# A change to a kernel

A Trainium2 kernel in Tile. Each change is traced through the code before it is run; then its result is given, and at the end why.

## The inputs

From the reference program:

~~~python
D_MODEL = 1024
BATCH = 1
SEQ = 2048
DEPTH = 1
GRID_W = 64
MEM_TOKENS = 256
MLSTM_HEADS = 4
MLSTM_QK_DIM = 64
MLSTM_V_DIM = 128
MLSTM_CHUNK = 64
MLSTM_CONV = 5
NA_HEADS = 8
NA_HEAD_DIM = 32
NA_WIN_ROWS = 8
NA_WIN_COLS = 16
MEM_HEADS = 4
MEM_HEAD_DIM = 64
N_BRANCH = 3
D_FF = 4 * D_MODEL
EPS = 1e-6
MLSTM_QK_W = MLSTM_HEADS * MLSTM_QK_DIM
MLSTM_V_W = MLSTM_HEADS * MLSTM_V_DIM
NA_W = NA_HEADS * NA_HEAD_DIM
MEM_W = MEM_HEADS * MEM_HEAD_DIM
IN_SPLITS = (2 * MLSTM_QK_W, MLSTM_V_W, MLSTM_V_W, 2 * MLSTM_HEADS, 2 * MLSTM_HEADS,
             3 * NA_W, MEM_W, N_BRANCH * D_MODEL)
D_IN = sum(IN_SPLITS)
kernel_name = 'hybrid_mlstm_natten_memxattn_block'
_drawn_inputs = setup_inputs
def setup_inputs(seed: int = 0) -> dict:
    key = jax.random.key(seed)
    ks = jax.random.split(key, 24)
    nrm = lambda k, shape, scale: jax.random.normal(k, shape, jnp.float32) * scale
    gain = lambda k, shape: 1.0 + 0.1 * jax.random.normal(k, shape, jnp.float32)
    L = DEPTH
    f_bias = (jnp.linspace(3.0, 6.0, MLSTM_HEADS, dtype=jnp.float32)[None, None, :]
              + nrm(ks[8], (L, 2, MLSTM_HEADS), 0.1))
    return {
        'x': nrm(ks[0], (BATCH, SEQ, D_MODEL), 1.0),
        'mem': nrm(ks[1], (BATCH, MEM_TOKENS, D_MODEL), 1.0),
        'g_mix': gain(ks[2], (L, D_MODEL)),
        'w_in': nrm(ks[3], (L, D_MODEL, D_IN), D_MODEL ** -0.5),
        'conv_w': nrm(ks[4], (L, MLSTM_CONV, 2 * MLSTM_QK_W), MLSTM_CONV ** -0.5),
        'conv_b': nrm(ks[5], (L, 2 * MLSTM_QK_W), 0.02),
        'b_igate': nrm(ks[6], (L, 2, MLSTM_HEADS), 0.1),
        'b_fgate': f_bias,
        'g_mlstm': gain(ks[7], (L, MLSTM_V_W)),
        'w_proj_mlstm': nrm(ks[9], (L, MLSTM_V_W, D_MODEL), MLSTM_V_W ** -0.5),
        'g_na_q': gain(ks[10], (L, NA_HEAD_DIM)),
        'g_na_k': gain(ks[11], (L, NA_HEAD_DIM)),
        'rpb': nrm(ks[12], (L, NA_HEADS, 2 * NA_WIN_ROWS - 1, 2 * NA_WIN_COLS - 1), 0.1),
        'w_proj_na': nrm(ks[13], (L, NA_W, D_MODEL), NA_W ** -0.5),
        'g_mem': gain(ks[14], (L, D_MODEL)),
        'w_mem_kv': nrm(ks[15], (L, D_MODEL, 2 * MEM_W), D_MODEL ** -0.5),
        'g_mem_q': gain(ks[16], (L, MEM_HEAD_DIM)),
        'g_mem_k': gain(ks[17], (L, MEM_HEAD_DIM)),
        'w_proj_mem': nrm(ks[18], (L, MEM_W, D_MODEL), MEM_W ** -0.5),
        'w_out': nrm(ks[19], (L, D_MODEL, D_MODEL), D_MODEL ** -0.5),
        'g_ffn': gain(ks[20], (L, D_MODEL)),
        'w_up': nrm(ks[21], (L, D_MODEL, D_FF), D_MODEL ** -0.5),
        'w_down': nrm(ks[22], (L, D_FF, D_MODEL), D_FF ** -0.5),
    }
def setup_inputs(seed=0):
    import zlib
    import numpy as np
    out = dict(_drawn_inputs(seed))
    spreads = {}
    factors = {'conv_b': 32.004,
     'b_igate': 64.0,
     'g_na_q': 6.629,
     'g_na_k': 6.582,
     'rpb': 28.737,
     'g_mem': 6.754,
     'g_mem_q': 8.0,
     'g_mem_k': 8.0,
     'g_mlstm': 7.255}
    for name, (base, spread) in spreads.items():
        noise = np.random.default_rng([zlib.crc32(name.encode()), seed]).standard_normal(out[name].shape)
        drawn = base * np.exp(spread * noise) if base else spread * noise
        out[name] = __import__('jax').numpy.asarray(drawn.astype(out[name].dtype))
    for name, factor in factors.items():
        out[name] = (out[name] * factor).astype(out[name].dtype)
    return out
~~~

## The kernel

This version passes the check below. Parts that the changes do not touch are left out, as marked.

~~~python
import numpy as np
import concourse.bass as bass
from concourse import mybir
F32 = mybir.dt.float32
F32R = mybir.dt.float32r
BF16 = mybir.dt.bfloat16
AF = mybir.ActivationFunctionType
ALU = mybir.AluOpType
AX = mybir.AxisListType
PSUM = bass.MemoryType.PSUM
DRAM = bass.MemoryType.DRAM
D = 1024
S = 2048
TB = 512
NB = S // TB
EPS = 1e-6
# ... lines 17 to 28 stand in the diff
    def ps(self, tag, shape=(128, 512)):
        self.n += 1
# ... lines 31 to 45 stand in the diff
        self.n += 1
        raw = self.p_w.tile([128, 2, 512], F32, name=f"wr_{self.n}", tag="wraw", bufs=2)
        nc.sync.dma_start(raw, src.rearrange("(k p) n -> p k n", p=128))
        w = self.p_w.tile([128, 2, 2, 512], F32R, name=f"ws_{self.n}", tag="wsp", bufs=6)
# ... lines 50 to 57 stand in the diff
        mm(out, lhs[0], rhs[1], start=False, stop=False)
        mm(out, lhs[1], rhs[0], start=False, stop=last)
    def run(self):
        tc = self.tc
        with tc.tile_pool(name="c", bufs=1) as self.p_c, \
             tc.tile_pool(name="dr", bufs=1, space=DRAM) as self.p_d, \
             tc.tile_pool(name="ps", bufs=1, space=PSUM) as self.p_ps_, \
             tc.tile_pool(name="w", bufs=1) as self.p_w, \
             tc.tile_pool(name="s2", bufs=14) as self.p_s2:
# ... lines 67 to 69 left out
            with tc.tile_pool(name="h", bufs=1) as self.p_h:
# ... lines 71 to 73 left out
                with tc.tile_pool(name="ml", bufs=1) as self.p_ml:
# ... lines 75 to 81 left out
    def debug(self):
        for k, ap in self.a.items():
            if k.startswith("dbg_"):
                src = self.scr[k[4:]]
                if isinstance(src, list):
# ... lines 87 to 90 left out
    def consts(self):
        nc, a = self.nc, self.a
        ct = lambda name, shape, dt=F32: self.p_c.tile(shape, dt, name=name)
        self.ident = ct("ident", [128, 128])
# ... lines 95 to 101 stand in the diff
    def scratch(self):
        d = lambda name, shape, dt=F32: self.p_d.tile(shape, dt, name=name)
        self.scr = dict(
            qk=d("s_qk", [128, 4, S]),
            v=[d(f"s_v{b}", [TB, 512]) for b in range(NB)],
            og=[d(f"s_o{b}", [TB, 512]) for b in range(NB)],
            gate=[d(f"s_g{b}", [24, 128, TB]) for b in range(NB)],
            qs=d("s_qs", [96, 8, 2, 8, 128]),
            ks=d("s_ks", [96, 8, S]),
            vna=d("s_vna", [S, 256]),
            hf=[d(f"s_hf{c}", [128, 512]) for c in range(S // 128)],
            hna=d("s_hna", [128, 2, 2, S]),
            hmem=d("s_hmem", [128, 2, 2, S]),
            x2=[d(f"s_x2{b}", [TB, D]) for b in range(NB)],
            ig=d("s_ig", [8, S]),
# ... lines 117 to 135 stand in the diff
        for t, src in enumerate(srcs):
            xt = src()
            ss = self.small(1)
# ... lines 139 to 142 left out
            nc.vector.scalar_tensor_tensor(xh, xt, r, gbc, ALU.mult, ALU.mult)
            for g in range(2):
                p = self.ps("tr", (128, 4, 128))
# ... lines 146 to 150 left out
                nc.scalar.activation(hi, p, AF.Copy)
                nc.vector.tensor_tensor(lo, p, hi.bitcast(F32), ALU.subtract)
# ... lines 153 to 159 left out
    def phase_1(self):
# ... lines 161 to 180 left out
        nc.vector.tensor_scalar(self.gna[:, 0:1], gna[:, 0:1], 32 ** -0.5, None, ALU.mult)
        nc.vector.tensor_copy(self.gna[:, 1:2], gna[:, 1:2])
        self.mem_setup()
        for b in range(NB):
            self.block_a(b)
        self.drain()
    def wsrc(self, w, c0, rows=range(4)):
        return [w[q * 256:(q + 1) * 256, c0:c0 + 512] for q in rows]
    def lhs_tok(self, hT, k, t):
        sl = slice(t * 128, (t + 1) * 128)
        return hT[:, 0, k, sl], hT[:, 1, k, sl]
    def tok_group(self, lhsT, w, t):
        p = self.ps("mm")
        for k in range(8):
            wq, kk = w[k // 2], k % 2
            self.mm3(p, self.lhs_tok(lhsT, k, t), (wq[:, 0, kk], wq[:, 1, kk]), k == 0, k == 7)
        return p
    def ch_group(self, w, c, rhs, ks=range(8)):
        p = self.ps("mm")
        cs = slice(c * 128, (c + 1) * 128)
        for k in ks:
            wq, kk = w[k // 2], k % 2
            self.mm3(p, (wq[:, 0, kk, cs], wq[:, 1, kk, cs]), (rhs[:, 0, k], rhs[:, 1, k]), k == ks[0], k == ks[-1])
        return p
    def block_a(self, b):
# ... lines 206 to 220 stand in the diff
        s = self.s2([128, 512])
# ... lines 222 to 280 stand in the diff
        last = b == NB - 1
        n = TB + 2 if last else TB
        self.n += 1
        z = self.p_a.tile([128, TB + 6], F32, name=f"cz_{self.n}", tag="cz", bufs=2)
        nc.vector.tensor_copy(z[:, 0:4], self.halo[:, c])
        nc.scalar.activation(z[:, 4:4 + TB], p, AF.Copy)
# ... lines 287 to 291 left out
        nc.vector.tensor_scalar(y, z[:, 0:n], self.cw[:, c, 0:1], self.cw[:, c, 5:6], ALU.mult, ALU.add)
        for k in range(1, 5):
            nc.vector.scalar_tensor_tensor(y, z[:, k:k + n], self.cw[:, c, k:k + 1], y, ALU.mult, ALU.add)
        th = self.p_a.tile([128, TB + 2], F32, name=f"ct_{self.n}", tag="cy", bufs=3)[:, :n]
        nc.scalar.activation(th, y, AF.Tanh, scale=8.0 if c < 2 else 1.0)
        nc.vector.scalar_tensor_tensor(y, th, 1.0, y, ALU.add, ALU.mult)
        j0 = 2 if b == 0 else 0
        t0 = b * TB - 2
        nc.sync.dma_start(self.scr["qk"][:, c, t0 + j0:t0 + n], y[:, j0:n])
    def ml_consts(self):
        nc, p = self.nc, self.p_ml
        t = lambda name, shape, dt=F32: p.tile(shape, dt, name=name)
        self.mask = []
        for d in range(2):
# ... lines 306 to 310 left out
            self.mask.append(m)
# ... lines 312 to 319 left out
                                pattern=[[-1, 4], [0, 128]], channel_multiplier=1)
        self.ep = t("ep", [4, 2, 2, 64])
        nc.vector.memset(self.ep, 0.0)
# ... lines 323 to 341 stand in the diff
        self.gml = t("gml", [128, 512])
# ... lines 343 to 349 stand in the diff
        nc = self.nc
        view = lambda ap: ap.rearrange("r (s t) -> (r s) t", t=128)
        f, e, u, l = [self.s2([128, 128]) for _ in range(4)]
        nc.sync.dma_start(f, view(self.scr["fg"]))
        nc.scalar.activation(e, f, AF.Abs)
        nc.scalar.activation(e, e, AF.Exp, scale=-1.0)
        nc.vector.tensor_scalar(u, e, 1.0, None, ALU.add)
        nc.scalar.activation(l, u, AF.Ln)
        nc.vector.scalar_tensor_tensor(u, u, -1.0, e, ALU.add, ALU.subtract)
        nc.scalar.activation(e, l, AF.Exp, scale=-1.0)
        nc.vector.tensor_tensor(u, u, e, ALU.mult)
        nc.vector.tensor_tensor(l, l, u, ALU.subtract)
        nc.vector.scalar_tensor_tensor(l, f, 0.0, l, ALU.min, ALU.subtract)
# ... lines 363 to 389 stand in the diff
        else:
# ... lines 391 to 419 stand in the diff
        first = c == (0 if d == 0 else 15)
        final = c == (15 if d == 0 else 0)
        tl = 127 if d == 0 else 0
# ... lines 423 to 432 stand in the diff
        pd = self.ps("mx", (128, 4, 128))
        nc.tensor.matmul(pd, R["at"][:, cs], rd, start=True, stop=False)
        nc.tensor.matmul(pd, self.identb, self.mask[d], start=False, stop=True)
        de = self.s2([128, 4, 128])
        nc.scalar.activation(de, pd, AF.Exp)
        pt = self.s2([128, 4, 128])
        par = lambda x, i: x.rearrange("p (a b) t -> p a b t", b=2)[:, :, i]
        for i in range(2):
            psc = self.ps("mx", (128, 2, 128))
            hp = slice(i * 64, i * 64 + 64)
            for j in range(2):
                nc.tensor.matmul(psc[:, j], qk[hp, 2 + j], qk[hp, j], start=True, stop=True)
            nc.vector.tensor_tensor(par(pt, i), psc, par(de, i), ALU.mult)
        yield
        if not final:
# ... lines 448 to 458 stand in the diff
        for h in range(4):
            hp = slice((h % 2) * 64, (h % 2) * 64 + 64)
            o = pn[h % 2][:, h // 2]
            nc.tensor.matmul(o, pt[:, h], v1[:, h], start=True, stop=first)
            if not first:
                nc.tensor.matmul(o, qw[hp, h // 2], C[hp, h // 2], start=False, stop=True)
        if not final:
            pu = self.ps("mx", (128, 2, 129))
            for h in range(4):
                hp = slice((h % 2) * 64, (h % 2) * 64 + 64)
                nc.tensor.matmul(pu[hp, h // 2], kw[:, h], v1[:, h], start=True, stop=True)
            Cn = self.row("C%d" % d, (128, 2, 129))
            for j in range(2):
# ... lines 472 to 478 stand in the diff
        for j in range(2):
            nc.scalar.activation(den[:, j::2], pn[j][:, :, 128], AF.Abs)
        nc.vector.tensor_tensor(den, den, R["em"][:, cc], ALU.max)
        rec = self.small(4)
        nc.vector.reciprocal(rec, den)
        h = self.s2([128, 4, 128])
# ... lines 485 to 491 stand in the diff
        yield
        hf = self.s2([128, 4, 128])
        nc.sync.dma_start(hf, self.scr["hf"][c].rearrange("t (h e) -> t h e", h=4))
        og = self.s2([128, 512])
        nc.sync.dma_start(og, self.scr["og"][b][cs])
        nc.vector.tensor_tensor(h, h, hf, ALU.add)
        nc.gpsimd.tensor_tensor(hf, h, h, ALU.mult)
        ss = self.small(4)
        nc.vector.tensor_reduce(ss, hf, AX.X, ALU.add)
        rs = self.rstd(ss, 128)
        nc.vector.scalar_tensor_tensor(og, og, 1.0, self.gml, ALU.add, ALU.mult)
        nc.vector.tensor_tensor(h, h, rs.unsqueeze(2).to_broadcast([128, 4, 128]), ALU.mult)
        h2 = h.rearrange("p a b -> p (a b)")
        nc.vector.tensor_tensor(h2, h2, og, ALU.mult)
        yield
# ... lines 507 to 514 stand in the diff
        z = self.s2([128, 16, 32])
        nc.scalar.activation(z.rearrange("p a b -> p (a b)"), p, AF.Copy)
        sq = self.s2([128, 16, 32])
        nc.gpsimd.tensor_tensor(sq, z, z, ALU.mult)
        ss = self.small(16)
        nc.vector.tensor_reduce(ss, sq, AX.X, ALU.add)
        r = self.rstd(ss, 32)
        yield
        t0 = b * TB + t * 128
        for qk in range(2):
            for hg in range(2):
                i0 = qk * 8 + hg * 4
                zn = self.p_a.tile([128, 4, 3, 32], F32, name=f"zn{self.n}_{i0}_{t}_{b}", tag="zn", bufs=2)
                for h in range(4):
                    i = i0 + h
                    nc.vector.tensor_scalar(zn[:, h], z[:, i].unsqueeze(1).to_broadcast([128, 3, 32]), r[:, i:i + 1], None, ALU.mult)
                pt = self.ps("tr", (128, 4, 128))
                for h in range(4):
                    nc.tensor.transpose(pt[0:96, h], zn[:, h].rearrange("p a b -> p (a b)"), self.ident)
                st = self.s2([128, 512], F32R)
                g = self.gna[:, qk:qk + 1]
                lo = slice(64, 96) if qk == 0 else slice(32, 64)
                if qk == 0:
                    for half in range(2):
                        sv = st[:, half * 256:(half + 1) * 256].rearrange("p (a c) -> p a c", c=32)
                        pv = pt.rearrange("p h (r c) -> p (h r) c", c=64)[:, :, half * 32:half * 32 + 32]
                        nc.scalar.activation(sv[0:96], pv[0:96], AF.Copy, scale=g)
                        nc.vector.scalar_tensor_tensor(sv[lo], pv[lo], g[lo], sv[lo].bitcast(F32), ALU.mult, ALU.subtract)
                        dst = self.scr["qs"][:, 2 * b + t // 2, half, hg * 4:hg * 4 + 4, (t % 2) * 64:(t % 2) * 64 + 64]
                        nc.sync.dma_start(dst, sv[0:96].rearrange("p (h r) c -> p h (r c)", r=2).bitcast(F32))
                else:
                    sv = st.rearrange("p (h t) -> p h t", h=4)
                    nc.scalar.activation(sv[0:96], pt[0:96], AF.Copy, scale=g)
                    nc.vector.scalar_tensor_tensor(sv[lo], pt[lo], g[lo], sv[lo].bitcast(F32), ALU.mult, ALU.subtract)
                    nc.sync.dma_start(self.scr["ks"][:, hg * 4:hg * 4 + 4, t0:t0 + 128], sv[0:96].bitcast(F32))
            yield
    def na_group(self, g):
# ... lines 552 to 557 left out
        for hg in range(2):
# ... lines 559 to 564 left out
            for half in range(2):
# ... lines 566 to 578 left out
                for h in range(4):
                    psc = self.ps("mx")
# ... lines 581 to 583 left out
                    mx = self.small(1)
                    nc.vector.tensor_tensor_reduce(sb[:, :nk], psc[:, :nk], bias[:, h, :nk], -1.0, 3e38, ALU.add, ALU.min, mx)
                    sm = self.small(1)
                    nc.scalar.activation(sb[:, :nk], sb[:, :nk], AF.Exp, scale=-1.0, bias=mx, accum_out=sm)
                    rs = self.small(1)
# ... lines 589 to 602 left out
                    pts.append(pt)
                    yield
                po = self.ps("mx")[:, 0:128]
                for j, (r0, n) in enumerate(kts):
# ... lines 607 to 609 left out
                hv = ho.rearrange("p l (r c) -> p l r c", c=64)[:, :, :, half * 32:half * 32 + 32]
                pv = po.rearrange("p (r c) -> p r c", c=32)
                nc.scalar.activation(hv[:, 0], pv, AF.Copy)
                nc.vector.tensor_tensor(hv[:, 1], pv, hv[:, 0].bitcast(F32), ALU.subtract)
                yield
            nc.sync.dma_start(self.scr["hna"][:, :, hg, g * 256:(g + 1) * 256], ho.bitcast(F32))
    def mem_setup(self):
# ... lines 617 to 620 left out
        nc.vector.tensor_scalar(self.gmqk[:, 0:1], gq[:, 0:1], 0.125, None, ALU.mult)
        nc.vector.tensor_copy(self.gmqk[:, 1:2], gq[:, 1:2])
        self.mk1 = p_a.tile([128, 4, 256], F32R, name="mk1")
        self.mklo = p_a.tile([64, 4, 256], F32R, name="mklo")
        self.mv = p_a.tile([128, 2, 256], F32, name="mv")
# ... lines 626 to 632 stand in the diff
            nc.scalar.activation(z, p, AF.Copy)
            nc.vector.tensor_copy(self.mv[:, t], z[:, 256:512])
            pt = self.mem_norm(z[:, 0:256])
            hi = self.mk1[:, :, t * 128:(t + 1) * 128]
            nc.scalar.activation(hi, pt, AF.Copy, scale=self.gmqk[:, 1:2])
            nc.vector.scalar_tensor_tensor(self.mklo[:, :, t * 128:(t + 1) * 128], pt[0:64], self.gmqk[0:64, 1:2],
                                           hi[0:64].bitcast(F32), ALU.mult, ALU.subtract)
    def mem_norm(self, z):
        nc = self.nc
        z4 = z.rearrange("p (h e) -> p h e", h=4)
        sq = self.s2([128, 4, 64])
        nc.gpsimd.tensor_tensor(sq, z4, z4, ALU.mult)
        ss = self.small(4)
        nc.vector.tensor_reduce(ss, sq, AX.X, ALU.add)
        r = self.rstd(ss, 64)
        zn = self.s2([128, 4, 2, 64])
        for h in range(4):
            nc.vector.tensor_scalar(zn[:, h], z4[:, h].unsqueeze(1).to_broadcast([128, 2, 64]), r[:, h:h + 1], None, ALU.mult)
        pt = self.ps("tr", (128, 4, 128))
# ... lines 652 to 654 left out
    def mem_unit(self, b, t, z):
        nc = self.nc
        pt = self.mem_norm(z[:, 256:512])
        q = self.s2([128, 4, 128], F32R)
        g = self.gmqk[:, 0:1]
        nc.scalar.activation(q, pt, AF.Copy, scale=g)
        nc.vector.scalar_tensor_tensor(q[64:128], pt[64:128], g[64:128], q[64:128].bitcast(F32), ALU.mult, ALU.subtract)
        yield
        ptp = []
        for hp in range(2):
            psc = self.ps("mx", (128, 2, 256))
            for j in range(2):
                h = 2 * hp + j
                nc.tensor.matmul(psc[:, j], q[:, h], self.mk1[:, h], start=True, stop=False)
                nc.tensor.matmul(psc[:, j], q[0:64, h], self.mklo[:, h], start=False, stop=True)
            nm = self.small(2)
            nc.vector.tensor_reduce(nm, psc, AX.X, ALU.max, negate=True)
            sm = self.small(2)
            e = self.s2([128, 2, 256])
            for j in range(2):
                nc.scalar.activation(e[:, j], psc[:, j], AF.Exp, bias=nm[:, j:j + 1], accum_out=sm[:, j:j + 1])
            rs = self.small(2)
            nc.vector.reciprocal(rs, sm)
            for j in range(2):
                nc.vector.tensor_scalar(e[:, j], e[:, j], rs[:, j:j + 1], None, ALU.mult)
            tp = self.ps("tr", (128, 4, 128))
            for j in range(2):
                for kt in range(2):
                    nc.tensor.transpose(tp[:, 2 * j + kt], e[:, j, kt * 128:(kt + 1) * 128], self.ident)
            pT = self.s2([128, 4, 128])
            nc.scalar.activation(pT, tp, AF.Copy)
            ptp.append(pT)
            yield
        po = self.ps("mx", (128, 4, 128))
        for hp in range(2):
            for kt in range(2):
                for j in range(2):
                    h = 2 * hp + j
                    nc.tensor.matmul(po[j * 64:(j + 1) * 64, hp], self.mv[:, kt, h * 64:(h + 1) * 64], ptp[hp][:, 2 * j + kt],
                                     start=kt == 0, stop=kt == 1, tile_position=(0, j * 64))
        ho = self.s2([128, 2, 2, 128], F32R)
        nc.scalar.activation(ho[:, 0], po[:, 0:2], AF.Copy)
        nc.vector.tensor_tensor(ho[:, 1], po[:, 0:2], ho[:, 0].bitcast(F32), ALU.subtract)
        t0 = b * TB + t * 128
        nc.sync.dma_start(self.scr["hmem"][:, :, :, t0:t0 + 128], ho.bitcast(F32))
        yield
    def phase_3(self):
        for b in reversed(range(NB)):
            self.block_b1(b)
    def block_b1(self, b):
        nc, a = self.nc, self.a
        mix = self.p_b.tile([128, 2, 8, TB], F32R, name=f"mix{b}", tag="mix", bufs=2)
        ts = slice(b * TB, (b + 1) * TB)
        nc.sync.dma_start(mix[:, :, 0:4].bitcast(F32), self.scr["hm"][b])
        for l in range(2):
            nc.sync.dma_start(mix[:, l, 4:6].bitcast(F32), self.scr["hna"][:, l, :, ts])
            nc.sync.dma_start(mix[:, l, 6:8].bitcast(F32), self.scr["hmem"][:, l, :, ts])
# ... lines 712 to 720 stand in the diff
                for br in range(3):
                    g = self.s2([128, 512])
                    nc.sync.dma_start(g, self.scr["gate"][b][br * 8 + n])
                    p = self.ch_group(w, cc, mix, kr[br])
                    nc.vector.scalar_tensor_tensor(g, g, 1.0, p, ALU.add, ALU.mult)
                    if acc is None:
                        acc = g
                    else:
                        nc.vector.tensor_tensor(acc, acc, g, ALU.add)
                    self.pump(1)
# ... lines 731 to 737 stand in the diff
                nc.sync.dma_start(xr, a["x"][r0:r0 + 128, half * 512:half * 512 + 512])
                p = self.tok_group(yT, w, t)
                nc.vector.tensor_tensor(xr, xr, p, ALU.add)
                nc.sync.dma_start(self.scr["x2"][b][t * 128:(t + 1) * 128, half * 512:half * 512 + 512], xr)
                self.pump(1)
    def phase_4(self):
        nc, a = self.nc, self.a
        nc.sync.dma_start(self.gbc, a["g_ffn"])
        for b in reversed(range(NB)):
            acc = []
            def loader(t, b=b, acc=acc):
                def load():
                    x = self.p_m.tile([128, D], F32, name=f"acc{b}_{t}", tag="acc", bufs=8)
                    nc.sync.dma_start(x, self.scr["x2"][b][t * 128:(t + 1) * 128])
                    acc.append(x)
                    return x
                return load
            xT = self.p_m.tile([128, 2, 8, TB], F32R, name=f"x2T{b}", tag="x2T", bufs=1)
            self.norm_transpose([loader(t) for t in range(4)], xT)
# ... lines 757 to 764 stand in the diff
                        nc.scalar.activation(r, p, AF.Relu)
                        s = self.s2([128, 512])
                        nc.vector.scalar_tensor_tensor(s, p, 0.0, r, ALU.max, ALU.mult)
                        t_ = self.p_m.tile([128, 2, TB], F32R, name=f"aT{b}_{c}_{half}_{cc}", tag="aT", bufs=11)
                        nc.scalar.activation(t_[:, 0], s, AF.Copy)
# ... lines 770 to 777 stand in the diff
                        for k in range(8):
                            wq, kk = w[k // 2], k % 2
                            self.mm3(p, (aT[k][:, 0, ts], aT[k][:, 1, ts]), (wq[:, 0, kk], wq[:, 1, kk]), k == 0, k == 7)
                        x = acc[t][:, half * 512:half * 512 + 512]
                        nc.vector.tensor_tensor(x, x, p, ALU.add)
                        if c == 3:
                            r0 = b * TB + t * 128
                            nc.sync.dma_start(a["out"][r0:r0 + 128, half * 512:half * 512 + 512], x)
class PsPool:
    BUFS = dict(mm=2, tr=2, mx=4)
    def __init__(self, pool):
        self.pool = pool
    def tile(self, shape, dt, name, tag, padded_shape=None):
        n = int(np.prod(shape[1:]))
        t = self.pool.tile([128, 512], dt, name=name, tag=tag, bufs=self.BUFS[tag])
        t = t[:, :n]
        if len(shape) == 3:
            t = t.rearrange("p (a b) -> p a b", b=shape[2])
        return t
def _rpb_layout(rpb):
    h = rpb.shape[0]
# ... lines 799 to 801 left out
    for half in range(2):
        for c in range(32):
            qc = half * 32 + c
            cs = min(max(qc - 8, 0), 48)
# ... lines 806 to 811 left out
def layout(inp):
# ... lines 813 to 823 left out
    return dict(
        x=g["x"], mem=g["mem"], g_mix=bc(g["g_mix"]), g_ffn=bc(g["g_ffn"]), g_mem=bc(g["g_mem"]),
        w_in=w, w_if=wif.reshape(8, 128, 100).transpose(1, 0, 2), b_if=bif,
# ... lines 827 to 830 left out
        w_proj_na=g["w_proj_na"], w_proj_mem=g["w_proj_mem"], w_out=g["w_out"],
        w_up=g["w_up"], w_down=g["w_down"])
# ... lines 833 to 847 left out
~~~

## The check

Each version is built for the chip and then run in the instruction-level simulator with its race detector on. The run must end, and the outputs must be finite and agree with the reference within bounds. A version can fail by a data race, a semaphore race, a deadlock, NaN or inf, wrong values, a read of memory that it has not written, or a refusal by the build. The simulator fills memory that was never written with NaN and refuses most reads of bytes that still belong to an earlier tile. Tile gives a tile its slot at its first write; tiles of one tag take their slots in the order in which the code first writes them, while other ready work may be reordered; a deadlock over slots is found when the kernel is built.

## Change 1, to the kernel above

~~~diff
--- before.py
+++ after.py
@@ -17,12 +17,18 @@
 NEG = -1e30
 FF = 4096
 ROWS, GW = 32, 64
+GATES_1 = {0: [], 1: [], 2: [2], 3: [3]}
+GATES_2 = [1, 0]
+SPILL = [0, 1]
+RATE = {0: 3, 1: 3, 2: 3, 3: 4}
+RATE_2 = 3
 PIECES = dict(qk=0, v=512, o=1024, naqk=1552, navm=2064, gate=2576)
 class Body:
     def __init__(self, tc, a):
         self.tc, self.nc, self.a = tc, tc.nc, a
         self.n = 0
-        self.todo = []
+        self.todo, self.soon = [], []
+        self.wplan, self.wnext = self.plan(), None
     def s2(self, shape, dt=F32, bufs=None):
         self.n += 1
         return self.p_s2.tile(shape, dt, name=f"s2_{self.n}", tag="s2", padded_shape=None)
@@ -31,15 +37,15 @@
         return self.p_ps.tile(list(shape), F32, name=f"{tag}_{self.n}", tag=tag, padded_shape=[128, 512] if len(shape) == 2 else None)
     def pump(self, k):
         for _ in range(k):
-            while self.todo:
-                g = self.todo[0]
+            while self.soon or self.todo:
+                q = self.soon or self.todo
                 try:
-                    next(g)
+                    next(q[0])
                     break
                 except StopIteration:
-                    self.todo.pop(0)
+                    q.pop(0)
     def drain(self):
-        while self.todo:
+        while self.soon or self.todo:
             self.pump(1)
     def wquarter(self, src):
         nc = self.nc
@@ -50,8 +56,33 @@
         nc.scalar.activation(w[:, 0], raw, AF.Copy)
         nc.vector.tensor_tensor(w[:, 1], raw, w[:, 0].bitcast(F32), ALU.subtract)
         return w
-    def wpiece(self, srcs):
-        return [self.wquarter(s) for s in srcs]
+    def plan(self):
+        a = self.a
+        win = a["w_in"]
+        out = [self.wsrc(a["w_mem_kv"], 0)]
+        gates = [self.wsrc(win, PIECES["gate"] + 512 * j) for j in range(6)]
+        for b in range(NB):
+            out += [self.wsrc(win, PIECES[n]) for n in ("naqk", "navm", "qk", "v", "o")]
+            for g in GATES_1[b]:
+                out += gates
+        for g in GATES_2:
+            out += gates
+        for b in range(NB):
+            for half in range(2):
+                cols = slice(half * 512, half * 512 + 512)
+                out.append([a["w_proj_mlstm"][0:256, cols], a["w_proj_mlstm"][256:512, cols],
+                            a["w_proj_na"][:, cols], a["w_proj_mem"][:, cols]])
+            out += [self.wsrc(a["w_out"], 512 * j) for j in range(2)]
+        for b in range(NB):
+            for c in range(4):
+                out += [self.wsrc(a["w_up"], c * 1024 + 512 * j) for j in range(2)]
+                out += [[a["w_down"][c * 1024 + q * 256:c * 1024 + (q + 1) * 256, j * 512:j * 512 + 512] for q in range(4)]
+                        for j in range(2)]
+        return out
+    def take(self):
+        w = self.wnext or [self.wquarter(s) for s in self.wplan.pop(0)]
+        self.wnext = [self.wquarter(s) for s in self.wplan.pop(0)] if self.wplan else None
+        return w
     def mm3(self, out, lhs, rhs, first, last):
         mm = self.nc.tensor.matmul
         mm(out, lhs[0], rhs[0], start=first, stop=False)
@@ -95,7 +126,7 @@
         nc.vector.memset(self.ident, 0.0)
         nc.gpsimd.affine_select(out=self.ident, in_=self.ident, compare_op=ALU.not_equal, fill=1.0,
                                 base=0, pattern=[[-1, 128]], channel_multiplier=1)
-        self.mhalf = ct("mhalf", [128, 64])
+        self.mhalf = ct("mhalf", [128, 16])
         nc.vector.memset(self.mhalf, -0.5)
         self.gbc = ct("gbc", [128, D])
         nc.sync.dma_start(self.gbc, a["g_mix"])
@@ -117,19 +148,19 @@
             fg=d("s_fg", [8, S]),
             lf=d("s_lf", [8, S]),
             hm=[d(f"s_hm{b}", [128, 2, 4, TB]) for b in range(NB)],
-            hT=[d(f"s_hT{b}", [128, 2, 8, TB]) for b in range(NB - 1)],
+            hT={b: d(f"s_hT{b}", [128, 2, 8, TB]) for b in SPILL},
         )
     def rstd(self, ss, n, out=None):
         nc = self.nc
         k = ss.shape[1]
         self.n += 1
-        r = self.p_c.tile([128, 64], F32, name=f"rs_{self.n}", tag="rs", bufs=4)[:, :k] if out is None else out
+        r = self.p_c.tile([128, 16], F32, name=f"rs_{self.n}", tag="rs", bufs=12)[:, :k] if out is None else out
         nc.gpsimd.tensor_scalar(r, ss, 1.0 / n, EPS, ALU.mult, ALU.add)
         nc.gpsimd.tensor_tensor(r, r, self.mhalf[:, :k], ALU.pow)
         return r
     def small(self, k):
         self.n += 1
-        return self.p_c.tile([128, 64], F32, name=f"sm_{self.n}", tag="sm", bufs=8)[:, :k]
+        return self.p_c.tile([128, 16], F32, name=f"sm_{self.n}", tag="sm", bufs=32)[:, :k]
     def norm_transpose(self, srcs, dst, gbc=None):
         nc = self.nc
         gbc = self.gbc if gbc is None else gbc
@@ -206,15 +237,29 @@
         nc, a = self.nc, self.a
         hT = self.p_h.tile([128, 2, 8, TB], F32R, name=f"hT{b}", tag="hT", bufs=1)
         self.norm_transpose([self.x_loader(a["x"][b * TB + t * 128:b * TB + (t + 1) * 128]) for t in range(4)], hT)
-        self.hT = hT
-        if b < NB - 1:
+        if b in SPILL:
             nc.sync.dma_start(self.scr["hT"][b], hT.bitcast(F32))
-        win = a["w_in"]
-        w = self.wpiece(self.wsrc(win, PIECES["qk"]))
+        w = self.take()
+        for t in range(4):
+            p = self.tok_group(hT, w, t)
+            self.soon.append(self.na_qk(b, t, p))
+            self.pump(RATE[b])
+        w = self.take()
+        for t in range(4):
+            p = self.tok_group(hT, w, t)
+            s = self.s2([128, 512])
+            nc.scalar.activation(s, p, AF.Copy)
+            r0 = b * TB + t * 128
+            nc.sync.dma_start(self.scr["vna"][r0:r0 + 128], s[:, 0:256])
+            self.soon.append(self.mem_unit(b, t, s))
+            self.pump(RATE[b])
+        w = self.take()
         for c in range(4):
             p = self.ch_group(w, c, hT)
             self.conv(b, c, p)
-            self.pump(1)
+            self.pump(RATE[b])
+        for g in {0: [0], 1: [1, 2], 2: [3, 4], 3: [5, 6, 7]}[b]:
+            self.todo.append(self.na_group(g))
         p = self.ps("mm", (128, 512))
         for k in range(8):
             self.mm3(p[0:100], (self.wif[:, 0, k], self.wif[:, 1, k]), (hT[:, 0, k], hT[:, 1, k]), k == 0, k == 7)
@@ -222,59 +267,52 @@
         nc.scalar.activation(s[0:100], p[0:100], AF.Identity, bias=self.bif)
         for j, name in enumerate(("ig", "ig", "fg", "fg")):
             nc.sync.dma_start(self.scr[name][4 * (j % 2):4 * (j % 2) + 4, b * TB:(b + 1) * TB], s[32 * j:32 * j + 4])
-        w = self.wpiece(self.wsrc(win, PIECES["naqk"]))
-        for t in range(4):
-            p = self.tok_group(hT, w, t)
-            self.todo.insert(0, self.na_qk(b, t, p))
-            self.pump(2)
-        w = self.wpiece(self.wsrc(win, PIECES["navm"]))
-        for t in range(4):
-            p = self.tok_group(hT, w, t)
-            s = self.s2([128, 512])
-            nc.scalar.activation(s, p, AF.Copy)
-            r0 = b * TB + t * 128
-            nc.sync.dma_start(self.scr["vna"][r0:r0 + 128], s[:, 0:256])
-            for _ in self.mem_unit(b, t, s):
-                pass
-            self.pump(2)
-        for g in {0: [0], 1: [1, 2], 2: [3, 4], 3: [5, 6, 7]}[b]:
-            self.todo.append(self.na_group(g))
-        w = self.wpiece(self.wsrc(win, PIECES["v"]))
+        w = self.take()
         for t in range(4):
             p = self.tok_group(hT, w, t)
             s = self.s2([128, 512])
             nc.scalar.activation(s, p, AF.Copy)
             nc.sync.dma_start(self.scr["v"][b][t * 128:(t + 1) * 128], s)
-            self.pump(6)
-        w = self.wpiece(self.wsrc(win, PIECES["o"]))
+            self.pump(RATE[b])
+        w = self.take()
         for t in range(4):
             p = self.tok_group(hT, w, t)
             s = self.s2([128, 512])
             nc.scalar.activation(s, p, AF.Tanh, scale=0.5)
             nc.sync.dma_start(self.scr["og"][b][t * 128:(t + 1) * 128], s)
-            self.pump(6)
+            self.pump(RATE[b])
+        if GATES_1[b]:
+            self.gates(b, hT, RATE[b])
+    def gates(self, b, hT, rate):
+        for j in range(6):
+            w = self.take()
+            for c in range(4):
+                p = self.ch_group(w, c, hT)
+                s = self.s2([128, 512])
+                self.nc.scalar.activation(s, p, AF.Tanh, scale=0.5)
+                self.nc.sync.dma_start(self.scr["gate"][b][4 * j + c], s)
+                self.pump(rate)
     def phase_2(self):
         nc, a = self.nc, self.a
         self.ml_consts()
         self.ml_logsig()
-        for b in range(NB):
-            self.todo.append(self.ml_block(0, b))
-        for b in reversed(range(NB)):
-            self.todo.append(self.ml_block(1, b))
-        for b in reversed(range(NB)):
-            if b < NB - 1:
-                hT = self.p_h.tile([128, 2, 8, TB], F32R, name=f"hT{b}g", tag="hT", bufs=1)
-                nc.sync.dma_start(hT.bitcast(F32), self.scr["hT"][b])
-            else:
-                hT = self.hT
-            for j in range(6):
-                w = self.wpiece(self.wsrc(a["w_in"], PIECES["gate"] + 512 * j))
-                for c in range(4):
-                    p = self.ch_group(w, c, hT)
-                    s = self.s2([128, 512])
-                    nc.scalar.activation(s, p, AF.Tanh, scale=0.5)
-                    nc.sync.dma_start(self.scr["gate"][b][4 * j + c], s)
-                    self.pump(2)
+        fwd = (x for b in range(NB) for x in self.ml_block(0, b))
+        bwd = (x for b in reversed(range(NB)) for x in self.ml_block(1, b))
+        def both():
+            live = [fwd, bwd]
+            while live:
+                for g in list(live):
+                    try:
+                        next(g)
+                    except StopIteration:
+                        live.remove(g)
+                yield
+        self.hdone = set()
+        self.todo.append(both())
+        for b in GATES_2:
+            hT = self.p_h.tile([128, 2, 8, TB], F32R, name=f"hT{b}g", tag="hT", bufs=1)
+            nc.sync.dma_start(hT.bitcast(F32), self.scr["hT"][b])
+            self.gates(b, hT, RATE_2)
         self.drain()
     def conv(self, b, c, p):
         nc = self.nc
@@ -323,19 +361,19 @@
         nc.gpsimd.affine_select(out=self.ep, in_=self.ep, compare_op=ALU.not_equal, fill=1.0, base=0,
                                 pattern=[[-2, 2], [-1, 2], [0, 64]], channel_multiplier=1)
         self.rd = []
-        for i in range(3):
+        for i in range(2):
             r = t(f"rd{i}", [36, 4, 128])
             nc.vector.memset(r, 0.0)
             nc.vector.tensor_copy(r[32:36], self.bd)
             self.rd.append(r)
         self.nrd = 0
-        self.at = []
-        for i in range(2):
+        self.at = [[], []]
+        for i in range(4):
             r = t(f"at{i}", [36, TB])
             nc.vector.memset(r, 0.0)
             nc.vector.memset(r[0:4], 1.0)
-            self.at.append(r)
-        self.nat = 0
+            self.at[i % 2].append(r)
+        self.nat = [0, 0]
         self.carry = [None, None]
         self.rows = {}
         self.state = [None, None]
@@ -343,7 +381,7 @@
         raw = self.s2([128, 512])
         nc.sync.dma_start(raw, self.a["g_mlstm"])
         nc.vector.tensor_scalar(self.gml, raw, 0.5, None, ALU.mult)
-    def row(self, tag, shape=(36, TB), bufs=2):
+    def row(self, tag, shape, bufs=2):
         self.n += 1
         return self.p_ml.tile(list(shape), F32, name=f"{tag}_{self.n}", tag=tag, bufs=bufs)
     def ml_logsig(self):
@@ -363,27 +401,21 @@
         nc.sync.dma_start(view(self.scr["lf"]), l)
     def ml_block(self, d, b):
         nc = self.nc
-        ig = self.row("r_i", (4, TB))
-        lf = self.row("r_f", (4, TB))
+        ig = self.row("r_i", (4, TB), bufs=2)
+        lf = self.row("r_f", (4, TB), bufs=2)
         nc.sync.dma_start(ig, self.scr["ig"][4 * d:4 * d + 4, b * TB:(b + 1) * TB])
         nc.sync.dma_start(lf, self.scr["lf"][4 * d:4 * d + 4, b * TB:(b + 1) * TB])
         self.ml_rows(d, b, ig, lf)
         yield
         cs = range(4 * b, 4 * b + 4)
-        if d == 0:
-            for c in cs:
-                yield from self.ml_chunk(0, c)
-        else:
-            mix = self.p_ml.tile([128, 2, 4, TB], F32R, name=f"hm{b}", tag="hm", bufs=1)
-            for c in reversed(cs):
-                yield from self.ml_chunk(1, c, mix)
-            nc.sync.dma_start(self.scr["hm"][b], mix.bitcast(F32))
+        for c in (cs if d == 0 else reversed(cs)):
+            yield from self.ml_chunk(d, c)
     def ml_rows(self, d, b, ig, lf):
         nc = self.nc
         rev = (lambda x: x[:, ::-1]) if d else (lambda x: x)
         bs = self.row("r_b", (4, TB), bufs=1)
         nc.vector.tensor_tensor_scan(rev(bs), self.reset, rev(lf), 0.0, ALU.mult, ALU.add)
-        m = self.row("r_m", (4, TB + 1), bufs=2)
+        m = self.row(f"r_m{d}", (4, TB + 1), bufs=2)
         cm, ce = (m[:, 1:], m[:, 0:1]) if d == 0 else (m[:, :TB], m[:, TB:])
         if self.carry[d] is None:
             nc.vector.memset(ce, NEG)
@@ -391,29 +423,24 @@
             nc.vector.tensor_copy(ce, self.carry[d])
         nc.vector.tensor_tensor_scan(rev(cm), rev(lf), rev(ig), ce, ALU.add, ALU.max)
         self.carry[d] = m[:, TB:] if d == 0 else m[:, 0:1]
-        at = self.at[self.nat % 2]
-        self.nat += 1
+        at = self.at[d][self.nat[d] % 2]
+        self.nat[d] += 1
         nc.vector.tensor_tensor(at[32:36], ig, bs, ALU.subtract)
-        r = self.row("r_r", (4, TB))
+        r = self.row(f"r_r{d}", (4, TB), bufs=2)
         nc.vector.tensor_tensor(r, bs, cm, ALU.subtract)
-        w = self.row("r_w", (4, TB), bufs=1)
+        w = self.row(f"r_w{d}", (4, TB), bufs=2)
         ms = (m[:, 0:TB] if d == 0 else m[:, 1:]).rearrange("p (c t) -> p c t", t=128)
         ms = ms[:, :, 0:1] if d == 0 else ms[:, :, 127:128]
         nc.vector.tensor_tensor(w.rearrange("p (c t) -> p c t", t=128), r.rearrange("p (c t) -> p c t", t=128),
                                 ms.to_broadcast([4, 4, 128]), ALU.add)
         nc.scalar.activation(w, w, AF.Exp)
-        wb = self.row("r_wb", (128, 2, TB), bufs=2)
-        for j in range(2):
-            p = self.ps("mx")
-            nc.tensor.matmul(p, self.ep[:, j].rearrange("p a b -> p (a b)"), w, start=True, stop=True)
-            nc.scalar.activation(wb[:, j], p, AF.Copy)
         p = self.ps("mx", (128, 4, 128))
         for c in range(4):
             nc.tensor.transpose(p[:, c, 0:4], cm[:, c * 128:(c + 1) * 128], self.ident[0:4, 0:4])
-        em = self.row("r_em", (128, 4, 4))
+        em = self.row(f"r_em{d}", (128, 4, 4))
         nc.scalar.activation(em, p[:, :, 0:4], AF.Exp, scale=-1.0)
-        self.rows[d, b] = dict(at=at, r=r, wb=wb, em=em)
-    def ml_chunk(self, d, c, mix=None):
+        self.rows[d, b] = dict(at=at, r=r, w=w, em=em)
+    def ml_chunk(self, d, c):
         nc = self.nc
         b, cc = c // 4, c % 4
         cs = slice(cc * 128, cc * 128 + 128)
@@ -423,10 +450,10 @@
         R = self.rows[d, b]
         qk = self.s2([128, 4, 128])
         nc.sync.dma_start(qk, self.scr["qk"][:, :, c * 128:(c + 1) * 128])
-        v1 = self.p_ml.tile([128, 4, 129], F32, name=f"v1_{d}_{c}", tag="v1", bufs=2)
+        v1 = self.p_ml.tile([128, 4, 129], F32, name=f"v1_{d}_{c}", tag="v1", bufs=3)
         nc.gpsimd.memset(v1[:, :, 128:129], 1.0)
         nc.sync.dma_start(v1[:, :, 0:128], self.scr["v"][b][cs].rearrange("t (h e) -> t h e", h=4))
-        rd = self.rd[self.nrd % 3]
+        rd = self.rd[self.nrd % 2]
         self.nrd += 1
         nc.gpsimd.tensor_tensor(rd[0:4], self.bd, R["r"][:, cs].unsqueeze(1).to_broadcast([4, 4, 128]), ALU.mult)
         yield
@@ -448,11 +475,16 @@
             pk = self.ps("mx", (128, 4, 64))
             for j in range(2):
                 nc.tensor.transpose(pk.rearrange("p a b -> p (a b)")[:, j * 128:(j + 1) * 128], qk[:, 2 + j], self.ident)
-            kw = self.row("kw", (128, 4, 64))
+            kw = self.row("kw", (128, 4, 64), bufs=3)
             nc.vector.tensor_tensor(kw, pk, de[:, :, tl:tl + 1].to_broadcast([128, 4, 64]), ALU.mult)
         if not first:
-            qw = self.row("qw", (128, 2, 128))
-            nc.gpsimd.tensor_tensor(qw, qk[:, 0:2], R["wb"][:, :, cs], ALU.mult)
+            pw = self.ps("mx", (128, 2, 128))
+            for j in range(2):
+                nc.tensor.matmul(pw[:, j], self.ep[:, j].rearrange("p a b -> p (a b)"), R["w"][:, cs], start=True, stop=True)
+            wb = self.row("wb", (128, 2, 128), bufs=3)
+            nc.scalar.activation(wb, pw, AF.Copy)
+            qw = self.row("qw", (128, 2, 128), bufs=3)
+            nc.gpsimd.tensor_tensor(qw, qk[:, 0:2], wb, ALU.mult)
         yield
         C = self.state[d]
         pn = [self.ps("mx", (128, 2, 129)) for _ in range(2)]
@@ -472,7 +504,7 @@
                 if first:
                     nc.vector.tensor_copy(Cn[:, j], pu[:, j])
                 else:
-                    nc.vector.scalar_tensor_tensor(Cn[:, j], C[:, j], R["wb"][:, j, cc * 128 + tl:cc * 128 + tl + 1],
+                    nc.vector.scalar_tensor_tensor(Cn[:, j], C[:, j], wb[:, j, tl:tl + 1],
                                                    pu[:, j], ALU.mult, ALU.add)
             self.state[d] = Cn
         den = self.small(4)
@@ -485,7 +517,8 @@
         for j in range(2):
             nc.vector.tensor_tensor(par(h, j), pn[j][:, :, 0:128],
                                     rec[:, j::2].unsqueeze(2).to_broadcast([128, 2, 128]), ALU.mult)
-        if d == 0:
+        if c not in self.hdone:
+            self.hdone.add(c)
             nc.sync.dma_start(self.scr["hf"][c], h.rearrange("p a b -> p (a b)"))
             yield
             return
@@ -507,8 +540,12 @@
         p = self.ps("tr", (128, 4, 128))
         for j in range(4):
             nc.tensor.transpose(p[:, j], h[:, j], self.ident)
-        nc.scalar.activation(mix[:, 0, 0:4, cs], p, AF.Copy)
-        nc.vector.tensor_tensor(mix[:, 1, 0:4, cs], p, mix[:, 0, 0:4, cs].bitcast(F32), ALU.subtract)
+        self.n += 1
+        hm = self.p_ml.tile([128, 2, 4, 128], F32R, name=f"hm_{self.n}", tag="hm", bufs=2)
+        nc.scalar.activation(hm[:, 0], p, AF.Copy)
+        nc.vector.tensor_tensor(hm[:, 1], p, hm[:, 0].bitcast(F32), ALU.subtract)
+        for l in range(2):
+            nc.sync.dma_start(self.scr["hm"][b][:, l, :, cs], hm[:, l].bitcast(F32))
         yield
     def na_qk(self, b, t, p):
         nc = self.nc
@@ -626,7 +663,7 @@
         mT = self.p_h.tile([128, 2, 8, TB], F32R, name="memT", tag="hT", bufs=1)
         gbc = self.x_loader(a["g_mem"])()
         self.norm_transpose([self.x_loader(a["mem"][t * 128:(t + 1) * 128]) for t in range(2)], mT, gbc)
-        w = self.wpiece(self.wsrc(a["w_mem_kv"], 0))
+        w = self.take()
         for t in range(2):
             p = self.tok_group(mT, w, t)
             z = self.s2([128, 512])
@@ -712,9 +749,7 @@
         yT = self.p_b.tile([128, 2, 8, TB], F32R, name=f"yT{b}", tag="yT", bufs=1)
         kr = [range(0, 4), range(4, 6), range(6, 8)]
         for half in range(2):
-            cols = slice(half * 512, half * 512 + 512)
-            w = self.wpiece([a["w_proj_mlstm"][0:256, cols], a["w_proj_mlstm"][256:512, cols],
-                             a["w_proj_na"][:, cols], a["w_proj_mem"][:, cols]])
+            w = self.take()
             for cc in range(4):
                 n = half * 4 + cc
                 acc = None
@@ -731,7 +766,7 @@
                 nc.scalar.activation(yT[:, 0, n], acc, AF.Copy, scale=0.5)
                 nc.vector.scalar_tensor_tensor(yT[:, 1, n], acc, 0.5, yT[:, 0, n].bitcast(F32), ALU.mult, ALU.subtract)
         for half in range(2):
-            w = self.wpiece(self.wsrc(a["w_out"], half * 512))
+            w = self.take()
             for t in range(4):
                 xr = self.s2([128, 512])
                 r0 = b * TB + t * 128
@@ -757,8 +792,7 @@
             for c in range(4):
                 aT = []
                 for half in range(2):
-                    f0 = c * 1024 + half * 512
-                    w = self.wpiece(self.wsrc(a["w_up"], f0))
+                    w = self.take()
                     for cc in range(4):
                         p = self.ch_group(w, cc, xT)
                         r = self.s2([128, 512])
@@ -770,8 +804,7 @@
                         nc.vector.tensor_tensor(t_[:, 1], s, t_[:, 0].bitcast(F32), ALU.subtract)
                         aT.append(t_)
                 for half in range(2):
-                    w = self.wpiece([a["w_down"][c * 1024 + q * 256:c * 1024 + (q + 1) * 256, half * 512:half * 512 + 512]
-                                     for q in range(4)])
+                    w = self.take()
                     for t in range(4):
                         p = self.ps("mm")
                         ts = slice(t * 128, (t + 1) * 128)
~~~

### Trace

1. The diff, hunk by hunk.
 - Constants: `GATES_1`, `GATES_2`, `SPILL`, `RATE`, `RATE_2`; new queue `soon`; new `wplan`/`wnext`.
 - `pump`/`drain`: `soon` is served before `todo`.
 - `wpiece` gives way to `plan` and `take`: one weight piece prefetched (tags `wraw` 2, `wsp` 6).
 - `mhalf`, `rs`, `sm`: width 64 to 16; `rs` 4 to 12 slots, `sm` 8 to 32.
 - `scr["hT"]`: a dict over `SPILL`.
 - `block_a`: piece order naqk, navm, qk, gate vector, v, o; `mem_unit` becomes queued; gates split out.
 - `phase_2`: forward and backward mLSTM alternate in `both()`; gates for blocks 1 and 0.
 - `ml_consts`: `rd` 3 to 2, `at` two per direction. `ml_rows`: per-direction tags, `wb` no longer made there.
 - `ml_chunk`: `wb` per chunk through a `mx` bank; `hdone` decides store or combine; `hm` per chunk, stored straight to DRAM.
 - Phases 3 and 4 use `take()`.

2. Does the plan order equal the take order? Mem: one piece. Each block takes naqk, navm, qk, v, o, then six gates if `GATES_1[b]` (blocks 2, 3). The plan adds the same five and `out += gates` once for blocks 2 and 3. Phase 2 takes 6 for block 1 and 6 for block 0; the gate columns do not depend on the block. Phase 3 takes two projection pieces, then two `w_out` pieces; the plan's `w_out` line sits outside the `half` loop. Phase 4 takes two up and two down for each c. All match. At the last piece `if self.wplan else None` avoids a pop from an empty list.

3. Can the prefetch deadlock? `take` holds 4 `wsp` tiles and starts 4 more with 6 slots. Tiles 7 and 8 wait for quarters 0 and 1 of the current piece, whose last readers are the matmuls of the piece's last t or c, traced later. Those matmuls need only tiles 1 to 4, hT, and `mm` banks. The evacuations on ScalarE are ready work and may be placed ahead of the blocked `nc.scalar.activation(w[:, 0], raw, AF.Copy)`. `wraw` may be held by quarters 2 and 3 meanwhile, but the following `wraw` writes belong to the next `take`. No edge returns from the current matmuls to tiles 7 and 8, so there is no cycle in the printed lines.

4. Is a `mm` bank (2 slots) kept by an idle `na_qk`? `na_qk` yields three times: after `rstd` and after each `qk`. Rate 3 spends exactly those; on the next t the first pump meets StopIteration, pops, and starts the new generator at once. `z` is therefore copied from `p` before the next `tok_group`. At rate 4 the spare pump goes to `todo`. `soon` is empty at each block's start, because the mem units end inside the qk piece (16 yields against 12 pumps, then 4 more). At most one `mm` tile is parked.

5. `mem_unit` now spans pumps. It yields four times, so units lag: after t=3 unit 3 has not started and holds its `s`. Live `s2` tiles at worst: next `s`, `q`, one `pT`, `e`, new `pT`, or during `mem_norm` the squares and `zn`; about six. Can an attention group be suspended beneath it? Block 1 queues groups 1 and 2 with 24 pumps left; a group has 2·2·(4+1)=20 visible yields and one more per half in the left-out lines, 24 in all, so group 1 takes all the pumps and group 2 is not started in block 1. Group 1's last `ho` is still to be stored; if it is an `s2` tile the total is about 7 of 14. The allocation lines of `pt` and `ho` are left out, so this is not proved; nothing printed exceeds 14.

6. Do attention groups run before their inputs are written? Group g is appended after all naqk units were queued in `soon`, and `todo` runs only when `soon` is empty. `vna` is stored inline during navm. The DRAM writes are therefore traced before the reads. `self.drain()` ends phase 1 with nothing left that needs its pools.

7. hT spill: blocks 0 and 1 are stored, and `GATES_2` loads 1 then 0. Blocks 2 and 3 use hT while resident. The single hT slot is released by matmuls traced earlier each time.

8. Two `rd` buffers with two chains. A chain writes `rd[0:4]` in one step and reads it in its next turn; in between the other chain makes one step, hence at most one `rd` write, to the other index. With unequal chunk lengths (4 yields when storing, 6 when combining) that still holds. `at` is separate per direction and alternates by block; `carry`, `r_m{d}`, `r_w{d}` and `r_r{d}` have two slots per direction, with one block live and the next entering.

9. New `wb`: lhsT [4,128], rhs `R["w"][:, cs]` [4,128], output `pw[:, j]` in one bank, disjoint columns, each a complete group with `start=True, stop=True`. The Trainium skill's PSUM page says a first matmul clears bits, not data, so j=0 survives j=1. ScalarE reads `pw` from PSUM into SBUF; GpSimd then reads only `qk` and `wb` in SBUF, as it must. The state update reads `wb` only where `first` is false, the branch that defined it. A chain keeps one `wb`, `kw`, `qw` and `v1` at a time, against 3 slots. `mx`: at most `pn` ×2 plus `pu`, within one step, of 4.

10. `hdone`: forward does 0..7 and backward 15..8 with stores, then each meets chunks the other has stored. `hdone.add(c)` and the DMA to `hf[c]` are traced in one step, before any load. The sum is symmetric. `hm` [128,2,4,128] is written in both halves and stored per l into `[:, l, :, cs]`; four chunks fill TB. 84 turns per chain fit in 144 pumps, and `drain` follows.

11. Widths: the largest visible `rstd`/`small` is 16, in `na_qk`; this matches `mhalf` [128,16].

12. Space in phase 2, per-partition change: `r_wb` −8192, `r_w` +6144, `r_r` +4096, `r_m` +4104, `at` +4096, `rd` −2048, `em` +128, `hm` −8192, `v1` +2064, `kw` +1024, `qw` +1024, `wb` +3072: +7320, less 448 in the constants pool. Known large items: weights 57344, s2 28672, hT 32768, mLSTM roughly 85 KB, constants about 7.5 KB; this comes near 206 to 208 KiB against about 208 usable. The dtypes of the mask and `identb`, and some tiles, are in left-out lines, so the total cannot be formed. Overflow stays an open risk.

13. No printed line breaks ordering, shape or initialisation. The riskiest new access is the shared `rd` pair under alternating chains, closed by `for g in list(live)` giving one step each. The remaining doubts are SBUF space, then `s2` slots. The forecast is a pass, with a build refusal for space the likeliest alternative.

Verdict before the run: it passes the check (chance of passing: 74 in 100).

### Result

The version passed the check.

## Why change 1 passed

A near version deadlocked:

~~~text
DeadlockException: Deadlock detected!
Tile hT0g_13920 (needed by I-13921, InstDMACopy from kernel.py::314) is waiting for a slot of tag 'hT' of pool 'h' (bufs=1); all of that tag's slots are held by hT1g_11090.
Tile r_m_2173_11792 (needed by I-11793, InstTensorCopy from kernel.py::423) is waiting for a slot of tag 'r_m' of pool 'ml' (bufs=2); all of that tag's slots are held by r_m_2011_11146, r_m_2022_11175.
Tile r_i_2336_12472 (needed by I-12474, InstDMACopy from kernel.py::406) is waiting for a slot of tag 'r_i' of pool 'ml' (bufs=2); all of that tag's slots are held by r_i_2170_11786, r_i_2181_11815.
[cut]
~~~

From that version to this one (the hunks that bear on the fault; 9 others are left out):

~~~diff
--- before.py
+++ after.py
@@ -416,5 +416,5 @@
         bs = self.row("r_b", (4, TB), bufs=1)
         nc.vector.tensor_tensor_scan(rev(bs), self.reset, rev(lf), 0.0, ALU.mult, ALU.add)
-        m = self.row("r_m", (4, TB + 1), bufs=2)
+        m = self.row(f"r_m{d}", (4, TB + 1), bufs=2)
         cm, ce = (m[:, 1:], m[:, 0:1]) if d == 0 else (m[:, :TB], m[:, TB:])
         if self.carry[d] is None:
~~~

The easiest place to break is the carry between blocks. After a direction's first block, each block's `m` starts with `nc.vector.tensor_copy(ce, self.carry[d])`, and `self.carry[d]` is a view into the same direction's previous `m`. That copy is the new tile's first write and the old tile's last read, so both must hold slots at once. With `both()`, each direction keeps one such tile live, so under one shared tag a handover needs a third slot.

The near version had one tag, `self.row("r_m", (4, TB + 1), bufs=2)`. Forward block 0 and backward block 3 took both slots. Forward block 1's copy then needed a third, while block 0's tile could be released only after that copy: a cycle. The message shows it: `r_m_2173`, needed by an InstTensorCopy at kernel.py::423, the carry copy, with the slots held by `r_m_2011` and `r_m_2022` (the block assignment is likely). The stalled `r_i` and `hT` tiles are likely consequences.

Here `m = self.row(f"r_m{d}", (4, TB + 1), bufs=2)` gives each direction two slots. Block k+1 sits beside block k, and the third tile of a direction waits only for the first, whose last reader is the second's copy, already able to run. The slot rule comes from the check; the cycle comes from the code and message.

On a chip. No chip run of this version is shown, and a pass in the simulator leaves that open.

The trace in hindsight. The forecast was right. Step 8 carried the decisive point only in a clause: `r_m{d}` has two slots per direction, "with one block live and the next entering". It did not trace that the copy of `self.carry[d]` is both the new tile's first write and the old one's last read.

Step 8 is false in listing "`carry`" among names that "have two slots per direction": `self.carry` has one entry per direction, a view into `m`.

Steps 4 and 5 count the mem units at rate 3 for every block. In block 3, at rate 4, the navm piece has 16 pumps and unit 3 makes its four yields there; the conclusion stands.

These counts hold on recount: 84 turns, 144 pumps, +7320 and −448 bytes. The pass settles the space doubt of step 12 and the `s2` doubt of step 5. Step 5 rested on left-out lines, and step 12 on estimated totals and left-out dtypes.

To carry over. When two formerly sequential chains are interleaved, check each shared tag whose new tile is first written from the chain's previous tile: the old and the new tile hold slots at once while the other chain keeps its own, which separate tags with `bufs=2` allow here.
